# A change to a kernel

A Trainium2 kernel in raw Bass. Each change is traced through the code before it is run; then its result is given, and at the end why.

## The inputs

From the reference program:

~~~python
D_MODEL = 1024
BATCH = 1
SEQ = 2048
DEPTH = 1
CTX_LEN = 256
GRID_W = 64
MIX_W = D_MODEL
HEAD_DIM = 64
ATT_W = MIX_W // 2
HYENA_W = MIX_W - ATT_W
N_HEADS = ATT_W // HEAD_DIM
N_KV_HEADS = 2
GQA_GROUP = N_HEADS // N_KV_HEADS
KV_W = N_KV_HEADS * HEAD_DIM
ATT_SCALE = HEAD_DIM ** -0.5
WINDOW = 128
Q_BLOCK = 128
NEG_INF = -1e30
ROPE_THETA = 10000.0
ROPE_PAIRS = HEAD_DIM // 4
HYENA_ORDER = 2
HYENA_PROJ_W = (HYENA_ORDER + 1) * HYENA_W
HYENA_BANDS = 16
HYENA_EMB = 2 * HYENA_BANDS + 1
HYENA_FILTER_HIDDEN = 64
SHORT_CONV = 3
DECAY_TARGET = 1e-2
FAST_DECAY_PCT = 0.3
SLOW_DECAY_PCT = 1.5
K_OFF = ATT_W
V_OFF = ATT_W + KV_W
HY_OFF = ATT_W + 2 * KV_W
PROJ_W = HY_OFF + HYENA_PROJ_W
N_GROUPS = 4
EXPERTS_PER_GROUP = 8
N_EXPERTS = N_GROUPS * EXPERTS_PER_GROUP
EXPERT_HIDDEN = D_MODEL // 2
TOP_K = 2
MOE_BLOCK = 128
EPS = 1e-6
kernel_name = 'hymba_swa_hyena_hmoe_dit_block'
~~~

The reference program's inputs, by name, type and shape:

~~~text
x: float32 [1, 2048, 1024]
c: float32 [1, 1024]
ctx: float32 [1, 256, 1024]
c_ctx: float32 [1024]
ada_w: float32 [1, 1024, 6144]
ada_b: float32 [1, 6144]
norm1_w: float32 [1, 1024]
w_in: float32 [1, 1024, 2304]
q_norm_w: float32 [1, 64]
k_norm_w: float32 [1, 64]
attn_sink: float32 [1, 8]
hy_conv_w: float32 [1, 3, 1536]
hy_conv_b: float32 [1, 1536]
hy_w1: float32 [1, 33, 64]
hy_b1: float32 [1, 64]
hy_w2: float32 [1, 64, 64]
hy_b2: float32 [1, 64]
hy_w3: float32 [1, 64, 2048]
hy_sin_freq: float32 [1, 2, 64]
hy_skip: float32 [1, 2, 512]
group_norm_w: float32 [1, 1024]
w_out: float32 [1, 1024, 1024]
norm2_w: float32 [1, 1024]
router_g_w: float32 [1, 1024, 4]
router_g_b: float32 [1, 4]
router_e_w: float32 [1, 1024, 32]
router_e_b: float32 [1, 32]
exp_w1: float32 [1, 32, 1024, 512]
exp_w3: float32 [1, 32, 1024, 512]
exp_w2: float32 [1, 32, 512, 1024]
~~~

## The kernel

This version passes the check below. Parts that the changes do not touch are left out, as marked.

~~~python
from contextlib import ExitStack, contextmanager
import numpy as np
import concourse.bass as bass
from concourse import mybir
F32 = mybir.dt.float32
F32R = mybir.dt.float32r
I32 = mybir.dt.int32
U32 = mybir.dt.uint32
ALU = mybir.AluOpType
ACT = mybir.ActivationFunctionType
AX = mybir.AxisListType
P = 128
D = 1024
T = 2048
C = 256
KT = D // P
NT = T // P
HD = 64
NH, NKV = 8, 2
AW = 512
HW = 512
Q = 16
NE = 32
NG, EPG = 4, 8
FH = 512
EPS = 1e-6
SCALE = HD ** -0.5
NEG = -1e30
LANE = 128
NL = HW // LANE
NOWHERE = 4095
CAP = T
C_ADAB, C_N1, C_N2, C_GN, C_CW, C_CB, C_QN, C_KN, C_B1, C_B2, C_SF = 0, 48, 56, 64, 72, 108, 120, 121, 122, 123, 124
def constants():
# ... lines 35 to 117 left out
    k["pair_swap"] = (c[:, None] == (c[None, :] ^ 16)) * 1.0
    k["ident"] = np.eye(P)
# ... lines 120 to 130 stand in the diff
    out["token"] = (np.arange(P)[:, None] + P * np.arange(NT)[None]).astype(np.int32)
    return out
class Env:
    def __init__(self, nc, stack, inputs, debug=False):
        self.nc, self.stack, self.i, self.debug = nc, stack, inputs, debug
        self.sems = {}
    def sem(self, name):
        assert name not in self.sems
        self.sems[name] = self.nc.alloc_semaphore(name=name)
        return self.sems[name]
# ... lines 141 to 149 left out
    def sb(self, stack, name, shape, dt=F32):
        return stack.enter_context(self.nc.sbuf_tensor("sb_" + name, shape, dt))
    def ps(self, stack, name, shape, dt=F32):
        return stack.enter_context(self.nc.psum_tensor("ps_" + name, shape, dt))
# ... lines 154 to 158 left out
        self.eng, self.sem, self.n = eng, sem, 0
# ... lines 160 to 163 left out
    def wait(self, n=None):
        self.eng.wait_ge(self.sem, self.n if n is None else n)
def stage12(e, g):
    nc = e.nc
    steps = [(o, q) for q in range(Q) for o in range(2)]
    N = len(steps)
    NX = NT + 2
    CW = 384
    CHUNKS = T // 512
# ... lines 173 to 202 left out
        half = e.sb(st, "half", [P, 1])
# ... lines 204 to 206 left out
        tp = e.ps(st, "tp", [P, KT, P])
# ... lines 208 to 214 left out
        zeroed = e.sem("s1_zeroed")
# ... lines 216 to 268 left out
        tables = [
            (w3[0:64, :, :], w3_src[0]), (w3[64:, :, :], w3_src[1]),
            (fwd[:, :, :, :], i["dft_fwd"].rearrange("p (q r k) -> p q r k", q=Q, r=2)),
        ]
# ... lines 273 to 578 left out
def stage3(e, g):
    nc, i = e.nc, e.i
    PW = 256
    order = [2, 0, 1] + list(range(3, 9))
    CH = T // 512
    qk = [("k", 4, n) for n in range(CH)] + [("kc", 4, 0)] + [("q", ct, n) for ct in range(4) for n in range(CH)]
    hy = [(ct, n) for ct in range(12) for n in range(CH)]
    with e.stage() as st:
# ... lines 587 to 600 left out
        ld = e.sem("s3_tables_loaded")
# ... lines 602 to 619 left out
        dve = e.sem("s3_dve")
        zeroed = e.sem("s3_zeroed")
# ... lines 622 to 628 stand in the diff
            for n, pc in enumerate(order):
                if n >= 3:
                    sp.wait_ge(wdone, n - 2)
                src = i["w_in"][0, :, pc * PW:(pc + 1) * PW].rearrange("(k p) c -> p k c", p=P)
                sp.dma_start(w[:, n % 3, :, :], src).then_inc(ldw[n % 3], 16)
# ... lines 634 to 640 stand in the diff
                pc = order.index(ct // 2)
                pe.wait_ge(ldw[pc % 3], 16 * (pc // 3 + 1))
                if n >= 4:
                    pe.wait_ge(w_qw, n - 3)
                N = C if kind == "kc" else 512
# ... lines 646 to 653 left out
            def norm(n, kind):
                N = C if kind == "kc" else 512
# ... lines 656 to 659 left out
                pe.matmul(ap[:, b, 0:N], ones[:, :], sq[:, n % 2, 0:N], start=True, stop=True)
                pe.matmul(ap[:, b + 1, 0:N], swap[:, :], qw[:, n % 2, 0:N], start=True, stop=True).then_inc(aux, 1)
# ... lines 662 to 668 stand in the diff
                    for t in range(NV):
# ... lines 670 to 767 left out
        def _(ve):
# ... lines 769 to 778 left out
            for n, (kind, ct, c) in enumerate(qk):
                N = C if kind == "kc" else 512
# ... lines 781 to 799 left out
            for ct in range(12):
# ... lines 801 to 807 left out
                ch.wait()
                ch(ve.scalar_tensor_tensor(out=y[:, b, :], in0=u[:, b, 0:T], scalar=wc[0], in1=y[:, b, :],
                                           op0=ALU.mult, op1=ALU.add))
                ch.wait()
                ve.scalar_tensor_tensor(out=y[:, b, :], in0=u[:, b, 2:T + 2], scalar=wc[2], in1=y[:, b, :],
# ... lines 813 to 820 stand in the diff
                for h in range(2):
                    src = rot[HD * h:HD * h + HD, n % 2, 0:N]
                    if kind == "q":
# ... lines 824 to 830 stand in the diff
            pool.wait_ge(zeroed, 5)
def stage4(e, g):
    nc, i = e.nc, e.i
    jobs = [(2 * r + l, o) for r in range(NL // 2) for o in range(2) for l in range(2)]
    NJ = len(jobs)
# ... lines 836 to 851 left out
    with e.stage() as st:
# ... lines 853 to 858 left out
        sp_ = e.sb(st, "sp", [P, 4, 32, 32])
# ... lines 860 to 865 left out
        ld = e.sem("s4_forward_table_loaded")
# ... lines 867 to 1090 left out
            def copy(s, j, n, dst):
                u = use_of[s, j, n]
                if uses[u] != "a":
                    return
                act.wait_ge(r_mm, u + 1)
                act.copy(dst, by_step(rg[:, u % NB, :]) if s == "T2" else rg[:, u % NB, :]).then_inc(r_act, 1)
# ... lines 1097 to 1138 left out
        def _(ve):
            ch = Chain(ve, dve)
            def copy(s, j, n, dst):
                u = use_of[s, j, n]
                if uses[u] != "v":
                    return
                ve.wait_ge(r_mm, u + 1)
                ve.tensor_copy(dst, by_step(rg[:, u % NB, :]) if s == "T2" else rg[:, u % NB, :]).then_inc(r_dve, 1)
# ... lines 1147 to 1168 left out
            for j in range(NJ + 1):
                back, front = j >= 1, j + 1 < NJ
# ... lines 1171 to 1186 left out
        def _(pool):
# ... lines 1188 to 1195 left out
class Tile:
    def __init__(self, half, off):
        self.half, self.par = half + off // 2, off % 2
        self.n = 2 * half + off
    def back(self, k):
        return Tile(self.half, self.par - k)
def wait(eng, sem, value):
# ... lines 1203 to 1219 stand in the diff
    with e.stage() as st:
        with nc.sbuf_tensor("sb_raw_wo", [P, KT, D], F32) as wo:
            pass
        wol = e.sb(st, "wol", [P, KT, D], F32R)
        woh = e.sb(st, "woh", [P, KT, D], F32R)
# ... lines 1225 to 1231 stand in the diff
        ones = e.sb(st, "ones", [P, 1])
# ... lines 1233 to 1249 stand in the diff
        mixl = e.sb(st, "mixl", [P, KT, P], F32R)
        xr = [e.sb(st, f"xres{b}", [P, D]) for b in range(2)]
        x2 = [e.sb(st, f"x2_{b}", [P, D]) for b in range(2)]
        xn = [e.sb(st, f"xn2_{b}", [P, D]) for b in range(2)]
        h2T = e.sb(st, "h2T", [P, KT, P])
        lg = e.sb(st, "lg", [P, 2, NG + NE])
        gexp = e.sb(st, "gexp", [P, 2, NG])
        r4 = e.sb(st, "r4", [P, 2, 16])
        oh = e.sb(st, "oh", [P, 4, 8])
        powers = e.sb(st, "powers", [P, 3])
        selg = e.sb(st, "selg", [P, NG, EPG])
        pick = e.sb(st, "pick", [P, 2, 3, NE])
        pos = e.sb(st, "pos", [P, 2, NE])
# ... lines 1263 to 1276 stand in the diff
        filled = e.sem("s5_table_filled")
        ld_q = [e.sem(f"s5_queries_loaded{b}") for b in range(2)]
        ld_x = [e.sem(f"s5_rows_loaded{b}") for b in range(2)]
        qk = e.sem("s5_scores")
        sm = e.sem("s5_scores_masked")
        nmx = e.sem("s5_maximum")
        ex = e.sem("s5_exponentials")
        esn = e.sem("s5_sink_argument")
# ... lines 1285 to 1291 stand in the diff
        t1 = e.sem("s5_mixer_turned")
        t1v = e.sem("s5_mixer_turned_copied_v")
# ... lines 1294 to 1302 left out
        lgd = e.sem("s5_logits_copied")
        rt1 = e.sem("s5_experts_picked")
        gex = e.sem("s5_gate_exponentials")
# ... lines 1306 to 1311 left out
        ps = e.sem("s5_pool")
        ld_h = [e.sem(f"s5_hyena_rows_loaded{b}") for b in range(2)]
        n2d = e.sem("s5_residual_variance_inverted")
# ... lines 1315 to 1321 stand in the diff
                  (rb[:, 0:NG], i["router_g_b"][0].partition_broadcast(P)),
# ... lines 1323 to 1330 stand in the diff
                sp.dma_start(dst, src).then_inc(ld, 16)
            def step(t, scores, values, project, route, place):
# ... lines 1333 to 1342 stand in the diff
                if values:
                    wait(sp, res, t.n - 1)
                    sp.dma_start(xr[t.par][:, :], i["x"][0, bass.ds(t.n * P, P), :]).then_inc(ld_x[t.par], 16)
                if route:
                    b = t.back(2)
                    sp.wait_ge(res, b.n + 1)
                    sp.dma_start(e.out[0, bass.ds(b.n * P, P), :], x2[b.par][:, :]).then_inc(st_x[b.par], 16)
                    sp.wait_ge(xnd, b.n + 1)
                    sp.dma_start(g.xn_dram[bass.ds(b.n * P, P), :], xn[b.par][:, :]).then_inc(st_x[b.par], 16)
            pipeline(sp, step)
            for b in range(2):
                sp.wait_ge(st_x[b], 32 * (NT // 2))
        @block.gpsimd
        def _(pool):
            carry = g.carry
            pool.memset(fill, NOWHERE).then_inc(setup, 1)
# ... lines 1359 to 1393 stand in the diff
                    pool.wait_ge(sq2, b.n + 1)
                    pool.sem_inc(passed_p, 1)
                    do(pool.tensor_scalar(n2[:, 2:3], n2[:, 3:4], 1.0 / D, EPS, ALU.mult, ALU.add))
                    rsqrt(n2[:, 0:1], n2[:, 2:3], 1).then_inc(n2d, 1)
# ... lines 1398 to 1403 stand in the diff
                    pool.sem_inc(passed_p, 1)
                    do(pool.tensor_tensor(pxs[:, 0, :], pxs[:, 0, :], carry[:, :], ALU.add))
# ... lines 1406 to 1421 left out
                    pool.wait_ge(rec_ok, pl.n + 1)
                    pool.sem_inc(passed_p, 1)
                    for k in range(2):
                        pool.indirect_dma_start(g.table[0:NE * CAP, :],
# ... lines 1426 to 1509 stand in the diff
                if project:
                    pe.wait_ge(mxn, pj.n + 1)
                    for k in range(KT):
# ... lines 1513 to 1554 stand in the diff
                    wait(act, sqa, min(ro.n + 2, NT) if isinstance(ro.n, int) else ro.n + 2)
                    wait(act, xnd, ro.n)
                    act.activation(xn[ro.par][:, :], x2[ro.par][:, :], ACT.Square, accum_out=n2[:, 3:4]).then_inc(sq2, 1)
                head(1)
                head(2)
                if place:
                    act.wait_ge(rt1, pl.n + 1)
                    act.activation(gexp[:, pl.par, :], lg[:, pl.par, 0:NG], ACT.Exp, bias=r4[:, pl.par, 0:1],
                                   accum_out=r4[:, pl.par, 4:5])
                    act.activation(r4[:, pl.par, 5:6], r4[:, pl.par, 3:4], ACT.Exp).then_inc(gex, 1)
                head(3)
                head(4)
                if route:
                    act.wait_ge(t2, ro.n + 1)
                    wait(act, rt, ro.n)
                    for k in range(4, KT):
                        ins = act.activation(h2T[:, k, :], M[:, 1, (k % 4) * P:(k % 4 + 1) * P], ACT.Identity,
                                             bias=g.mods[:, 0, 24 + k:25 + k], scale=g.scale2[:, k:k + 1])
                    ins.then_inc(t2a, 1)
                head(5)
                head(6)
                if project:
                    act.wait_ge(t1, pj.n + 1)
# ... lines 1578 to 1583 stand in the diff
                if values:
                    act.wait_ge(att, t.n + 1)
                    act.wait_ge(ld_h[t.par], 16 * (t.half + 1))
# ... lines 1587 to 1589 left out
                    act.activation(mixn[:, 1, :], mix[t.par][:, 1, :], ACT.Square, accum_out=ms[:, t.par, 1:2]).then_inc(sqa, 1)
            pipeline(act, step)
        @block.vector
# ... lines 1593 to 1633 stand in the diff
                head(4)
                if route:
                    ve.wait_ge(t2, ro.n + 1)
                    wait(ve, rt, ro.n)
# ... lines 1638 to 1641 left out
                if place:
                    ve.wait_ge(px, pl.n + 1)
                    wait(ve, rec_ok, pl.n)
                    ve.tensor_copy(pxs[:, :, :], R[:, 64:192].rearrange("p (a b) -> p a b", a=2)[:, :, 0:NE]).then_inc(pxr, 1)
                head(5)
                head(6)
                if route:
                    ve.wait_ge(rt, ro.n + 1)
                    wait(ve, rec_ok, ro.n - 1)
                    ve.tensor_tensor(lg[:, ro.par, :], R[:, 0:NG + NE], rb[:, :], ALU.add).then_inc(lgd, 1)
                head(7)
                if project:
                    ve.wait_ge(t1a, pj.n + 1)
                    wait(ve, op, 2 * pj.n)
                    ve.tensor_tensor(mixl[:, :, :].rearrange("p k t -> p (k t)"), M[:, :, :].rearrange("p a b -> p (a b)"),
                                     mixh[:, :, :].rearrange("p k t -> p (k t)").bitcast(F32), ALU.subtract).then_inc(t1v, 1)
# ... lines 1658 to 1689 stand in the diff
    FT = FH // P
    PARTS = 4
    LOT = 32
# ... lines 1693 to 1698 left out
    with e.stage() as st:
# ... lines 1700 to 1720 left out
        lg = e.sb(st, "lot_gated", [P, 2, 2 * LOT])
# ... lines 1722 to 1727 left out
        ld = e.sem("s6_gate_row_loaded")
# ... lines 1729 to 1752 left out
        lgd = e.sem("s6_lot_gated")
# ... lines 1754 to 1761 left out
        passed = e.sem("s6_waits_passed")
# ... lines 1763 to 1803 left out
            def do(ins):
                ins.then_inc(cnt0, 1)
                ve.wait_ge(cnt0, 1)
                ve.sem_clear(cnt0)
# ... lines 1808 to 2094 left out
def program(nc, inputs, out, debug=False):
    with ExitStack() as stack:
# ... lines 2097 to 2099 left out
        g.cols = e.sb(stack, "cols", [P, P])
# ... lines 2101 to 2103 left out
        g.ident = e.sb(stack, "ident", [P, P])
        g.filt_dram = e.dram("filt", [2, NL, Q, 2, P, LANE])
        g.gate_dram = e.dram("gate", [2 * D])
        g.hy_dram = e.dram("hy_in", [3, T, HW])
        mid = stack.enter_context(ExitStack())
        g.hT = mid.enter_context(nc.sbuf_tensor("sb_hT", [P, KT, T], F32, side="right"))
        g.hcT = mid.enter_context(nc.sbuf_tensor("sb_hcT", [P, KT, C], F32, side="right"))
        stage12(e, g)
# ... lines 2112 to 2118 stand in the diff
        g.hyo_dram = e.dram("hy_out", [T, HW])
        stage4(e, g)
        g.xn_dram = e.dram("xn", [T, D])
# ... lines 2122 to 2142 left out
~~~

## The check

Each version is built for the chip and then run in the instruction-level simulator with its race detector on. The run must end, and the outputs must be finite and agree with the reference within bounds. A version can fail by a data race, a semaphore race, a deadlock, NaN or inf, wrong values, a read of memory that it has not written, or a refusal by the build. The simulator fills memory that was never written with NaN and refuses most reads of bytes that still belong to an earlier tile.

## Change 1, to the kernel above

~~~diff
--- before.py
+++ after.py
@@ -120,11 +120,10 @@
     k["upper"] = (c[:, None] < c[None, :]) * 1.0
     qi, kj = np.arange(P)[:, None], np.arange(3 * P)[None, :] - P
     band = np.where(np.abs(kj - qi) <= P, 0.0, NEG)
-    k["mask"] = np.concatenate([np.zeros((P, C)), band], axis=1)
-    kb = np.zeros((1, NKV, C + T + 2 * P))
-    kb[:, :, C:C + P] = NEG
-    kb[:, :, C + P + T:] = NEG
-    k["key_bias"] = kb.reshape(1, -1)
+    masks = np.stack([np.concatenate([np.zeros((P, C)), band], axis=1)] * 3, axis=1)
+    masks[:, 0, C:C + P] = NEG
+    masks[:, 2, C + 2 * P:] = NEG
+    k["mask"] = masks.reshape(P, -1)
     k["rank8"] = np.broadcast_to(8.0 - np.arange(8)[None], (P, 8))
     k["slot0"] = np.broadcast_to(float(CAP) * np.arange(NE)[None], (P, NE))
     out = {n: np.ascontiguousarray(v, dtype=np.float32) for n, v in k.items()}
@@ -622,7 +621,7 @@
         mod_v = e.sem("s3_modulated_v")
         mod_a = e.sem("s3_modulated_a")
         NV, NQ = NT + 2, len(qk)
-        kpos = {"k": lambda n: C + P + 512 * n, "kc": lambda n: 0}
+        keys = {"k": lambda c: (slice(0, HD), P + 512 * c), "kc": lambda c: (slice(HD, 2 * HD), 0)}
         block = st.enter_context(nc.Block())
         @block.sync
         def _(sp):
@@ -634,7 +633,6 @@
                 if n == 0:
                     for dst, src in ((ones, "head_ones"), (swap, "pair_swap"), (cos, "rope_cos"), (sin, "rope_sin")):
                         sp.dma_start(dst[:, :], i[src]).then_inc(ld, 16)
-                    sp.dma_start(g.kT[HD:HD + 1, :, :].rearrange("p a t -> p (a t)"), i["key_bias"]).then_inc(ld, 16)
         @block.tensor
         def _(pe):
             def product(n, kind, ct, c):
@@ -662,7 +660,7 @@
             for n, (kind, ct, c) in enumerate(qk):
                 product(n, kind, ct, c)
                 if n == 1:
-                    pe.wait_ge(ld, 16 * 5)
+                    pe.wait_ge(ld, 16 * 4)
                 if n >= 1:
                     norm(n - 1, qk[n - 1][0])
                 if n == 4:
@@ -813,8 +811,8 @@
                                         op0=ALU.mult, op1=ALU.add).then_inc(conv, 1)
         @block.gpsimd
         def _(pool):
-            pool.memset(g.kT[0:HD, :, C:C + P], 0.0).then_inc(zeroed, 1)
-            pool.memset(g.kT[0:HD, :, C + P + T:], 0.0).then_inc(zeroed, 1)
+            pool.memset(g.kT[0:HD, :, 0:P], 0.0).then_inc(zeroed, 1)
+            pool.memset(g.kT[0:HD, :, P + T:], 0.0).then_inc(zeroed, 1)
             for n, (kind, ct, c) in enumerate(qk):
                 N = C if kind == "kc" else 512
                 pool.wait_ge(rotd, n + 1)
@@ -824,7 +822,8 @@
                         dst = g.q_dram[4 * c:4 * c + 4, :, 2 * ct + h, :].rearrange("b d t -> d b t")
                         src = src.rearrange("p (b t) -> p b t", t=P)
                     else:
-                        dst = g.kT[0:HD, h, kpos[kind](c):kpos[kind](c) + N]
+                        part, at = keys[kind](c)
+                        dst = g.kT[part, h, at:at + N]
                     pool.dma_start(dst, src).then_inc(st_q[n % 2], 16)
             for b in range(2):
                 pool.wait_ge(st_q[b], 32 * ((len(qk) - b + 1) // 2))
@@ -1203,17 +1202,8 @@
     if not (isinstance(value, int) and value <= 0):
         eng.wait_ge(sem, value)
 def pipeline(eng, step):
-    step(Tile(0, -1), True, False, False, False, False)
-    step(Tile(0, 0), True, True, False, False, False)
-    step(Tile(0, 1), True, True, True, False, False)
-    step(Tile(0, 2), True, True, True, True, False)
-    with eng.Fori(1, NT // 2 - 1) as j:
-        for off in (1, 2):
-            step(Tile(j, off), True, True, True, True, True)
-    step(Tile(0, NT - 1), False, True, True, True, True)
-    step(Tile(0, NT), False, False, True, True, True)
-    step(Tile(0, NT + 1), False, False, False, True, True)
-    step(Tile(0, NT + 2), False, False, False, False, True)
+    for n in range(-1, NT + 3):
+        step(Tile(0, n), n + 1 < NT, 0 <= n < NT, 0 <= n - 1 < NT, 0 <= n - 2 < NT, 0 <= n - 3)
 def stage5(e, g):
     nc, i = e.nc, e.i
     KEYS = C + 3 * P
@@ -1225,7 +1215,7 @@
         rw = e.sb(st, "rw", [P, KT, NG + NE])
         rb = e.sb(st, "rb", [P, NG + NE])
         g1 = e.sb(st, "g1row", [P, D])
-        mask = e.sb(st, "mask", [P, KEYS])
+        mask = e.sb(st, "mask", [P, 3, KEYS])
         nsink = e.sb(st, "nsink", [P, NH])
         sink = e.sb(st, "sink", [P, NH])
         upper = e.sb(st, "upper", [P, P])
@@ -1233,17 +1223,18 @@
         rank8 = e.sb(st, "rank8", [P, 8])
         slot0 = e.sb(st, "slot0", [P, NE])
         token = e.sb(st, "token", [P, NT], I32)
-        qb = [e.sb(st, f"qb{b}", [HD + 1, NH, P]) for b in range(2)]
-        pr = [e.sb(st, f"pr{b}", [P, NH, KEYS]) for b in range(2)]
-        fill = pr[1][:, :, :].rearrange("p a b -> p (a b)")[:, 0:(NE * CAP + P) * 2 // P].bitcast(I32)
+        qb = [e.sb(st, f"qb{b}", [2 * HD, NH, P]) for b in range(2)]
+        pr = e.sb(st, "pr", [P, NH, KEYS])
+        pt = e.sb(st, "pt", [P, NH * 5, P])
+        ot = e.sb(st, "ot", [P, NH // 2, P])
+        fill = pt[:, :, :].rearrange("p a b -> p (a b)")[:, 0:(NE * CAP + P) * 2 // P].bitcast(I32)
         mx = e.sb(st, "mx", [P, 2, NH])
         nm = e.sb(st, "nm", [P, 2, NH])
         rsum = e.sb(st, "rsum", [P, 2, NH])
         esk = e.sb(st, "esk", [P, 2, NH])
-        pt = e.sb(st, "pt", [P, 2, KEYS])
         mix = [e.sb(st, f"mix{b}", [P, 2, HW]) for b in range(2)]
         ms = e.sb(st, "ms", [P, 2, 2])
-        nw = e.sb(st, "nw", [P, 3, 2])
+        nw = e.sb(st, "nw", [P, 2, 2])
         n2 = e.sb(st, "n2", [P, 4])
         mixn = e.sb(st, "mixn", [P, 2, HW])
         mixh = e.sb(st, "mixh", [P, KT, P], F32R)
@@ -1263,14 +1254,14 @@
         pxs = e.sb(st, "pxs", [P, 2, NE])
         idx = e.sb(st, "idx", [P, 2, 2], I32)
         rec = e.sb(st, "rec", [P, 2, 2, 2], I32)
-        S = e.ps(st, "S", [P, 2, 512])
+        S = e.ps(st, "S", [P, 2 * 512])
         PT = e.ps(st, "PT", [P, 2, 512])
-        O = e.ps(st, "O", [P, NH, HD])
+        OT = e.ps(st, "OT", [P, 2, 2, P])
         M = e.ps(st, "M", [P, 2, 512])
         R = e.ps(st, "R", [P, 512])
         ld = e.sem("s5_tables_loaded")
         ld_later = e.sem("s5_later_tables_loaded")
-        wo_w = e.sem("s5_w_out_weighted")
+        ld_wo = e.sem("s5_w_out_loaded")
         wo_hi = e.sem("s5_w_out_high")
         wo_lo = e.sem("s5_w_out_low")
         setup = e.sem("s5_set_up")
@@ -1285,7 +1276,11 @@
         eso = e.sem("s5_sink_exponential")
         tp = e.sem("s5_exponentials_turned")
         tc = e.sem("s5_turned_copied")
-        pv = e.sem("s5_head_values")
+        pv = e.sem("s5_values_product")
+        otc = e.sem("s5_values_copied")
+        ott = e.sem("s5_values_turned")
+        mxr = e.sem("s5_mixer_rstd")
+        picked = e.sem("s5_picks_ready")
         att = e.sem("s5_attention_scaled")
         sqa = e.sem("s5_mixer_squares")
         mxn = e.sem("s5_mixer_normalised")
@@ -1315,7 +1310,7 @@
         passed = e.sem("s5_waits_passed_v")
         passed_p = e.sem("s5_waits_passed_p")
         block = st.enter_context(nc.Block())
-        tables = [(mask[:, :], i["mask"]), (sink[:, :], i["attn_sink"][0].partition_broadcast(P))]
+        tables = [(mask[:, :, :], i["mask"].rearrange("p (a k) -> p a k", a=3)), (sink[:, :], i["attn_sink"][0].partition_broadcast(P))]
         later = [
                   (upper[:, :], i["upper"]), (rank8[:, :], i["rank8"]), (slot0[:, :], i["slot0"]),
                   (token[:, :], i["token"]),
@@ -1323,8 +1318,9 @@
                   (rb[:, NG:], i["router_e_b"][0].partition_broadcast(P)),
                   (rw[:, :, 0:NG], i["router_g_w"][0].rearrange("(k p) n -> p k n", p=P)),
                   (rw[:, :, NG:], i["router_e_w"][0].rearrange("(k p) n -> p k n", p=P)),
-                  (g1[:, :], g.gate_dram[0:D].partition_broadcast(P)),
-                  (wo[:, :, :], i["w_out"][0].rearrange("(k p) n -> p k n", p=P))]
+                  (g1[:, :], g.gate_dram[0:D].partition_broadcast(P))]
+        order = [4 * (p % 2) + p // 2 for p in range(NH)]
+        turns = [(0, 1), (2,), (3,), (4,), (5, 6), (7,), (8,), (9,)]
         @block.sync
         def _(sp):
             for dst, src in tables:
@@ -1333,10 +1329,12 @@
                 if scores:
                     b = t.back(-1)
                     wait(sp, qk, 8 * (b.n - 1))
-                    sp.dma_start(qb[b.par][0:HD, :, :], g.q_dram[bass.ds(b.n, 1)].rearrange("a d h t -> (a d) h t"))\
-                      .then_inc(ld_q[b.par], 16)
+                    for part in (slice(0, HD), slice(HD, 2 * HD)):
+                        sp.dma_start(qb[b.par][part, :, :], g.q_dram[bass.ds(b.n, 1)].rearrange("a d h t -> (a d) h t"))\
+                          .then_inc(ld_q[b.par], 16)
                     wait(sp, mxn, b.n - 1)
                     if isinstance(b.n, int) and b.n == 0:
+                        sp.dma_start(wo[:, :, :], i["w_out"][0].rearrange("(k p) n -> p k n", p=P)).then_inc(ld_wo, 16)
                         for dst, src in later:
                             sp.dma_start(dst, src).then_inc(ld_later, 16)
                     sp.dma_start(mix[b.par][:, 1, :], g.hyo_dram[bass.ds(b.n * P, P), :]).then_inc(ld_h[b.par], 16)
@@ -1359,35 +1357,15 @@
             pool.memset(carry[:, :], 0.0).then_inc(setup, 1)
             pool.memset(powers[:, 0:1], -1.0).then_inc(setup, 1)
             pool.memset(powers[:, 1:3], -0.5).then_inc(setup, 1)
-            pool.wait_ge(setup, 8)
+            pool.wait_ge(setup, 6)
             pool.dma_start(g.table.rearrange("(p a) c -> p (a c)", p=P), fill).then_inc(filled, 16)
             pool.wait_ge(filled, 16)
-            pool.wait_ge(ld_later, 16 * len(later))
-            for k in range(KT):
-                pool.tensor_scalar(wo[:, k, :], wo[:, k, :], g.cols[:, C_GN + k:C_GN + k + 1], None, ALU.mult)\
-                    .then_inc(wo_w, 1)
-            pool.wait_ge(wo_w, KT)
-            for k in range(0, KT, 2):
-                part = slice(k, k + 2)
-                pool.tensor_copy(woh[:, part, :], wo[:, part, :]).then_inc(wo_hi, 1)
-                pool.wait_ge(wo_hi, k // 2 + 1)
-                pool.tensor_tensor(wol[:, part, :], wo[:, part, :], woh[:, part, :].bitcast(F32), ALU.subtract).then_inc(wo_lo, 1)
             def do(ins):
                 ins.then_inc(ps, 1)
                 pool.wait_ge(ps, 1)
                 pool.sem_clear(ps)
             def rsqrt(y, v, n):
                 return pool.tensor_tensor(y, v, powers[:, 1:1 + n], ALU.pow)
-            def largest(out, x, n):
-                do(pool.tensor_scalar(out, x[:, 0:1], x[:, 1:2], x[:, 2:3], ALU.max, ALU.max))
-                for k in range(3, n - 1, 2):
-                    do(pool.tensor_scalar(out, out, x[:, k:k + 1], x[:, k + 1:k + 2], ALU.max, ALU.max))
-                do(pool.tensor_scalar(out, out, x[:, n - 1:n], None, ALU.max))
-            def one_hot(out, x, m, n, col):
-                do(pool.tensor_scalar(out, x, m, None, ALU.is_equal))
-                do(pool.tensor_tensor(out, out, rank8[:, 0:n], ALU.mult))
-                largest(col, out, n)
-                do(pool.tensor_scalar(out, out, col, None, ALU.is_equal))
             def step(t, scores, values, project, route, place):
                 if route:
                     b = t.back(2)
@@ -1398,6 +1376,14 @@
                 if place:
                     pl = t.back(3)
                     b = pl.par
+                    pool.wait_ge(rt1, pl.n + 1)
+                    pool.sem_inc(passed_p, 1)
+                    do(pool.tensor_tensor(r4[:, b, 3:4], r4[:, b, 2:3], r4[:, b, 1:2], ALU.subtract))
+                    for k in range(2):
+                        do(pool.tensor_tensor(pick[:, b, k, :].rearrange("p (a c) -> p a c", a=NG),
+                                              oh[:, 0, 0:NG].unsqueeze(2).broadcast_to([P, NG, EPG]),
+                                              oh[:, 1 + k, :].unsqueeze(1).broadcast_to([P, NG, EPG]), ALU.mult))
+                    pool.tensor_tensor(pick[:, b, 2, :], pick[:, b, 0, :], pick[:, b, 1, :], ALU.add).then_inc(picked, 1)
                     pool.wait_ge(pxr, pl.n + 1)
                     wait(pool, sc[b], 32 * pl.half)
                     pool.wait_ge(gex, pl.n + 1)
@@ -1426,84 +1412,84 @@
                                                 bass.IndirectOffsetOnAxis(ap=idx[:, b, k:k + 1], axis=0),
                                                 rec[:, b, k, :], None, bounds_check=NE * CAP - 1,
                                                 oob_is_err=True).then_inc(sc[b], 16)
-                if route:
-                    rb_ = t.back(2)
-                    b = rb_.par
-                    pool.wait_ge(lgd, rb_.n + 1)
+                if values:
+                    pool.wait_ge(sqa, t.n + 1)
                     pool.sem_inc(passed_p, 1)
-                    c = r4[:, b, :]
-                    largest(c[:, 1:2], lg[:, b, 0:NG], NG)
-                    do(pool.tensor_scalar(c[:, 0:1], c[:, 1:2], -1.0, None, ALU.mult))
-                    one_hot(oh[:, 0, 0:NG], lg[:, b, 0:NG], c[:, 1:2], NG, c[:, 9:10])
-                    do(pool.tensor_tensor(selg[:, :, :], lg[:, b, NG:].rearrange("p (a c) -> p a c", a=NG),
-                                          oh[:, 0, 0:NG].unsqueeze(2).broadcast_to([P, NG, EPG]), ALU.mult))
-                    do(pool.tensor_tensor(selg[:, 0:2, :], selg[:, 0:2, :], selg[:, 2:4, :], ALU.add))
-                    do(pool.tensor_tensor(oh[:, 3, :], selg[:, 0, :], selg[:, 1, :], ALU.add))
-                    largest(c[:, 1:2], oh[:, 3, :], EPG)
-                    one_hot(oh[:, 1, :], oh[:, 3, :], c[:, 1:2], EPG, c[:, 9:10])
-                    do(pool.tensor_scalar(oh[:, 2, :], oh[:, 1, :], -3e38, None, ALU.mult))
-                    do(pool.tensor_tensor(oh[:, 3, :], oh[:, 2, :], oh[:, 3, :], ALU.add))
-                    largest(c[:, 2:3], oh[:, 3, :], EPG)
-                    one_hot(oh[:, 2, :], oh[:, 3, :], c[:, 2:3], EPG, c[:, 9:10])
-                    do(pool.tensor_tensor(c[:, 3:4], c[:, 2:3], c[:, 1:2], ALU.subtract))
-                    for k in range(2):
-                        do(pool.tensor_tensor(pick[:, b, k, :].rearrange("p (a c) -> p a c", a=NG),
-                                              oh[:, 0, 0:NG].unsqueeze(2).broadcast_to([P, NG, EPG]),
-                                              oh[:, 1 + k, :].unsqueeze(1).broadcast_to([P, NG, EPG]), ALU.mult))
-                    pool.tensor_tensor(pick[:, b, 2, :], pick[:, b, 0, :], pick[:, b, 1, :], ALU.add).then_inc(rt1, 1)
+                    do(pool.tensor_scalar(nw[:, 1, :], ms[:, t.par, :], 1.0 / HW, EPS, ALU.mult, ALU.add))
+                    rsqrt(nw[:, 0, :], nw[:, 1, :], 2).then_inc(mxr, 1)
             pipeline(pool, step)
             for b in range(2):
                 pool.wait_ge(sc[b], 32 * (NT // 2))
         @block.tensor
         def _(pe):
-            pe.wait_ge(setup, 8)
+            pe.wait_ge(setup, 6)
             def step(t, scores, values, project, route, place):
                 nx, pj, ro, pl = t.back(-1), t.back(1), t.back(2), t.back(3)
-                def head(h):
+                def head(p):
+                    if values:
+                        for c in turns[p]:
+                            pe.wait_ge(ex, 8 * t.n + (4 * c + 3) // 5 + 1)
+                            if c == 1:
+                                wait(pe, att, t.n)
+                            else:
+                                wait(pe, tc, 10 * t.n + (c - 1 if c else 0))
+                            for a in range(4):
+                                at = 4 * c + a
+                                ins = pe.transpose(PT[:, (t.par + c) % 2, a * P:(a + 1) * P],
+                                                   pr[:, at // 5, (at % 5) * P:(at % 5 + 1) * P], g.ident[:, :])
+                            ins.then_inc(tp, 1)
                     if scores:
-                        if h == 0:
-                            pe.wait_ge(ld_q[nx.par], 16 * (nx.half + 1))
-                        wait(pe, sm, 8 * nx.n + h)
-                        q = qb[nx.par][:, h, :]
+                        if p == 0:
+                            pe.wait_ge(ld_q[nx.par], 32 * (nx.half + 1))
+                        wait(pe, sm, 8 * nx.n + p)
+                        h = order[p]
                         kv = h // 4
-                        pe.matmul(S[:, 0, 0:C], q, g.kT[:, kv, 0:C], start=True, stop=True)
-                        pe.matmul(S[:, 0, C:512], q, g.kT[:, kv, bass.ds(nx.n * P + C, 2 * P)], start=True, stop=True)
-                        pe.matmul(S[:, 1, 0:P], q, g.kT[:, kv, bass.ds(nx.n * P + C + 2 * P, P)],
-                                  start=True, stop=True).then_inc(qk, 1)
-                    if values:
-                        pe.wait_ge(ex, 8 * t.n + h + 1)
-                        wait(pe, tc, 8 * t.n + h)
-                        for a in range(5):
-                            ins = pe.transpose(PT[:, a // 4, (a % 4) * P:(a % 4 + 1) * P],
-                                               pr[t.par][:, h, a * P:(a + 1) * P], g.ident[:, :])
-                        ins.then_inc(tp, 1)
-                        if h > 0:
-                            head_values(h - 1)
-                def head_values(h):
-                    kv = h // 4
-                    pe.wait_ge(tc, 8 * t.n + h + 1)
-                    if h == 0:
-                        wait(pe, att, t.n)
+                        pe.matmul(S[:, 512 - C:512], qb[nx.par][HD:2 * HD, h, :], g.kT[HD:2 * HD, kv, 0:C],
+                                  start=True, stop=True)
+                        pe.matmul(S[:, 512:512 + 3 * P], qb[nx.par][0:HD, h, :],
+                                  g.kT[0:HD, kv, bass.ds(nx.n * P, 3 * P)], start=True, stop=True).then_inc(qk, 1)
+                def tile_values(half):
+                    pe.wait_ge(tc, 10 * t.n + 5 * half + 5)
+                    if half == 0:
+                        wait(pe, otc, t.n)
                     for a in range(5):
-                        v = g.v[:, a, kv * HD:(kv + 1) * HD] if a < 2 else \
-                            g.v[:, bass.ds(t.n + a, 1), kv * HD:(kv + 1) * HD].rearrange("p a d -> p (a d)")
-                        ins = pe.matmul(O[:, h, :], pt[:, h % 2, a * P:(a + 1) * P], v,
-                                        start=(a == 0), stop=(a == 4), skip_group_check=True)
+                        for kv in range(2):
+                            v = g.v[:, a, kv * HD:(kv + 1) * HD] if a < 2 else \
+                                g.v[:, t.n + a, kv * HD:(kv + 1) * HD]
+                            x = pt[:, :, :].rearrange("p (h k a) t -> p k a h t", h=4, k=2)[:, kv, a, 2 * half:2 * half + 2, :]
+                            ins = pe.matmul(OT[kv * HD:(kv + 1) * HD, half, :, :], v, x, start=(a == 0), stop=(a == 4),
+                                            skip_group_check=True)
                     ins.then_inc(pv, 1)
-                for h in range(5):
-                    head(h)
+                def turn_values():
+                    pe.wait_ge(otc, t.n + 1)
+                    pe.wait_ge(tc, 10 * t.n + 9)
+                    for a in range(4):
+                        ins = pe.transpose(PT[:, t.par, a * P:(a + 1) * P], ot[:, a, :], g.ident[:, :])
+                    ins.then_inc(ott, 1)
+                def project_half(half):
+                    cs = slice(half * 512, (half + 1) * 512)
+                    for k in range(KT):
+                        pe.matmul(M[:, half, :], mixh[:, k, :], woh[:, k, cs], start=(k == 0), stop=False)
+                        pe.matmul(M[:, half, :], mixh[:, k, :], wol[:, k, cs], start=False, stop=False)
+                        ins = pe.matmul(M[:, half, :], mixl[:, k, :], woh[:, k, cs], start=False, stop=(k == KT - 1))
+                    ins.then_inc(op, 1)
+                for p in range(4):
+                    head(p)
                 if route:
                     pe.wait_ge(xnd, ro.n + 1)
                     for k in range(KT):
                         ins = pe.transpose(M[:, k // 4, (k % 4) * P:(k % 4 + 1) * P],
                                            xn[ro.par][:, k * P:(k + 1) * P], g.ident[:, :])
                     ins.then_inc(t2, 1)
+                if values:
+                    tile_values(0)
+                head(4)
                 if place:
-                    pe.wait_ge(rt1, pl.n + 1)
+                    pe.wait_ge(picked, pl.n + 1)
                     pe.matmul(R[:, 64:64 + NE], upper[:, :], pick[:, pl.par, 2, :], start=True, stop=True)
                     pe.matmul(R[:, 128:128 + NE], ones[:, :].broadcast_to([P, P]), pick[:, pl.par, 2, :], start=True, stop=True).then_inc(px, 1)
-                for h in range(5, 7):
-                    head(h)
+                for p in range(5, 7):
+                    head(p)
                 if route:
                     pe.wait_ge(t2v, ro.n + 1)
                     pe.wait_ge(t2a, ro.n + 1)
@@ -1513,42 +1499,47 @@
                         ins = pe.transpose(M[:, k // 4, (k % 4) * P:(k % 4 + 1) * P],
                                            mixn[:, k // 4, (k % 4) * P:(k % 4 + 1) * P], g.ident[:, :])
                     ins.then_inc(t1, 1)
+                head(7)
                 if route:
                     if place:
                         pe.wait_ge(pxr, pl.n + 1)
                     for k in range(KT):
                         ins = pe.matmul(R[:, 0:NG + NE], h2T[:, k, :], rw[:, k, :], start=(k == 0), stop=(k == KT - 1))
                     ins.then_inc(rt, 1)
-                head(7)
                 if values:
-                    head_values(7)
+                    tile_values(1)
                 if project and isinstance(t.n, int) and t.n == 1:
                     pe.wait_ge(ld_later, 16 * len(later))
-                    pe.wait_ge(wo_lo, KT // 2)
+                    pe.wait_ge(wo_lo, KT)
                 if project:
                     pe.wait_ge(t1v, pj.n + 1)
-                    for half in range(2):
-                        cs = slice(half * 512, (half + 1) * 512)
-                        for k in range(KT):
-                            pe.matmul(M[:, half, :], mixh[:, k, :], woh[:, k, cs], start=(k == 0), stop=False)
-                            pe.matmul(M[:, half, :], mixh[:, k, :], wol[:, k, cs], start=False, stop=False)
-                            ins = pe.matmul(M[:, half, :], mixl[:, k, :], woh[:, k, cs], start=False, stop=(k == KT - 1))
-                        ins.then_inc(op, 1)
+                    project_half(0)
+                if values:
+                    turn_values()
+                if project:
+                    project_half(1)
             pipeline(pe, step)
         @block.scalar
         def _(act):
             def step(t, scores, values, project, route, place):
                 nx, pj, ro, pl = t.back(-1), t.back(1), t.back(2), t.back(3)
-                def head(h):
+                def head(p):
                     if values:
-                        act.wait_ge(tp, 8 * t.n + h + 1)
-                        wait(act, pv, 8 * t.n + h - 1)
-                        act.copy(pt[:, h % 2, 0:512], PT[:, 0, :])
-                        act.copy(pt[:, h % 2, 512:KEYS], PT[:, 1, 0:P]).then_inc(tc, 1)
+                        if p == 0 and isinstance(t.n, int) and t.n == 0:
+                            act.wait_ge(filled, 16)
+                        for c in turns[p]:
+                            act.wait_ge(tp, 10 * t.n + c + 1)
+                            act.copy(pt[:, 4 * c:4 * c + 4, :].rearrange("p a t -> p (a t)"), PT[:, (t.par + c) % 2, :])\
+                               .then_inc(tc, 1)
                     if scores:
-                        act.wait_ge(nmx, 8 * nx.n + h + 1)
-                        act.activation(pr[nx.par][:, h, :], pr[nx.par][:, h, :], ACT.Exp, bias=nm[:, nx.par, h:h + 1],
-                                       scale=SCALE, accum_out=rsum[:, nx.par, h:h + 1]).then_inc(ex, 1)
+                        act.wait_ge(nmx, 8 * nx.n + p + 1)
+                        act.activation(pr[:, p, :], pr[:, p, :], ACT.Exp, bias=nm[:, nx.par, p:p + 1],
+                                       scale=SCALE, accum_out=rsum[:, nx.par, p:p + 1]).then_inc(ex, 1)
+                    if values and isinstance(t.n, int) and t.n == 0:
+                        if p == 0:
+                            act.wait_ge(ld_wo, 16)
+                        act.activation(woh[:, p, :], wo[:, p, :], ACT.Identity, scale=g.cols[:, C_GN + p:C_GN + p + 1])\
+                           .then_inc(wo_hi, 1)
                 head(0)
                 if route:
                     act.wait_ge(res, ro.n + 1)
@@ -1578,6 +1569,10 @@
                     wait(act, op, 2 * pj.n)
                     act.copy(mixh[:, :, :].rearrange("p k t -> p (k t)"), M[:, :, :].rearrange("p a b -> p (a b)")).then_inc(t1a, 1)
                 head(7)
+                if values:
+                    act.wait_ge(pv, 2 * t.n + 2)
+                    act.copy(ot[:, :, :].rearrange("p a t -> p (a t)"), OT[:, :, :, :].rearrange("p a b t -> p (a b t)"))\
+                       .then_inc(otc, 1)
                 if scores:
                     act.wait_ge(esn, nx.n + 1)
                     act.activation(esk[:, nx.par, :], esk[:, nx.par, :], ACT.Exp).then_inc(eso, 1)
@@ -1593,41 +1588,76 @@
         def _(ve):
             ve.wait_ge(ld, 16 * len(tables))
             ve.memset(ones[:, :], 1.0).then_inc(setup, 1)
-            for b in range(2):
-                ve.memset(qb[b][HD:HD + 1, :, :], 1.0).then_inc(setup, 1)
             ve.tensor_scalar(nsink[:, :], sink[:, :], -1.0, None, ALU.mult).then_inc(setup, 1)
-            ve.wait_ge(setup, 8)
+            ve.wait_ge(setup, 6)
             def do(ins):
                 ins.then_inc(dve, 1)
                 ve.wait_ge(dve, 1)
                 ve.sem_clear(dve)
             def step(t, scores, values, project, route, place):
                 nx, pj, ro, pl = t.back(-1), t.back(1), t.back(2), t.back(3)
-                def head(h):
+                def head(p):
                     if scores:
-                        ve.wait_ge(qk, 8 * nx.n + h + 1)
-                        wait(ve, tp, 8 * (nx.n - 2) + h + 1)
+                        edge = 1
+                        if isinstance(nx.n, int):
+                            edge = 0 if nx.n == 0 else 2 if nx.n == NT - 1 else 1
+                        ve.wait_ge(qk, 8 * nx.n + p + 1)
                         ve.sem_inc(passed, 1)
-                        ve.tensor_tensor_reduce(out=pr[nx.par][:, h, :], in0=S[:, :, :].rearrange("p a b -> p (a b)")[:, 0:KEYS],
-                                                in1=mask[:, :], scale=1.0, scalar=-3e38, op0=ALU.add, op1=ALU.max,
-                                                accum_out=mx[:, nx.par, h:h + 1]).then_inc(sm, 1)
-                        ve.wait_ge(sm, 8 * nx.n + h + 1)
-                        ve.tensor_scalar(nm[:, nx.par, h:h + 1], mx[:, nx.par, h:h + 1], -SCALE, nsink[:, h:h + 1],
-                                         ALU.mult, ALU.min).then_inc(nmx, 1)
+                        ve.tensor_tensor_reduce(out=pr[:, p, :], in0=S[:, 512 - C:512 + 3 * P],
+                                                in1=mask[:, edge, :], scale=1.0, scalar=-3e38, op0=ALU.add, op1=ALU.max,
+                                                accum_out=mx[:, nx.par, p:p + 1]).then_inc(sm, 1)
+                        ve.wait_ge(sm, 8 * nx.n + p + 1)
+                        ve.tensor_scalar(nm[:, nx.par, p:p + 1], mx[:, nx.par, p:p + 1], -SCALE,
+                                         nsink[:, order[p]:order[p] + 1], ALU.mult, ALU.min).then_inc(nmx, 1)
+                    if values and isinstance(t.n, int) and t.n == 0:
+                        ve.wait_ge(wo_hi, p + 1)
+                        ve.scalar_tensor_tensor(out=wol[:, p, :], in0=wo[:, p, :], scalar=g.cols[:, C_GN + p:C_GN + p + 1],
+                                                in1=woh[:, p, :].bitcast(F32), op0=ALU.mult, op1=ALU.subtract).then_inc(wo_lo, 1)
+                def one_hot(out, x, m, n):
+                    do(ve.scalar_tensor_tensor(out=out, in0=x, scalar=m, in1=rank8[:, 0:n], op0=ALU.is_equal, op1=ALU.mult))
+                    do(ve.tensor_reduce(out=r4[:, pl.par, 9:10], in_=out, axis=AX.X, op=ALU.max))
+                    return ve.tensor_scalar(out, out, r4[:, pl.par, 9:10], None, ALU.is_equal)
+                def pick_group():
+                    x, c = lg[:, pl.par, 0:NG], r4[:, pl.par, :]
+                    ve.wait_ge(lgd, pl.n + 1)
+                    wait(ve, picked, pl.n)
+                    ve.sem_inc(passed, 1)
+                    do(ve.tensor_reduce(out=c[:, 1:2], in_=x, axis=AX.X, op=ALU.max))
+                    do(ve.tensor_scalar(c[:, 0:1], c[:, 1:2], -1.0, None, ALU.mult))
+                    do(one_hot(oh[:, 0, 0:NG], x, c[:, 1:2], NG))
+                def pick_first():
+                    c = r4[:, pl.par, :]
+                    do(ve.tensor_tensor(selg[:, :, :], lg[:, pl.par, NG:].rearrange("p (a c) -> p a c", a=NG),
+                                        oh[:, 0, 0:NG].unsqueeze(2).broadcast_to([P, NG, EPG]), ALU.mult))
+                    do(ve.tensor_tensor(selg[:, 0:2, :], selg[:, 0:2, :], selg[:, 2:4, :], ALU.add))
+                    do(ve.tensor_tensor(oh[:, 3, :], selg[:, 0, :], selg[:, 1, :], ALU.add))
+                    do(ve.tensor_reduce(out=c[:, 1:2], in_=oh[:, 3, :], axis=AX.X, op=ALU.max))
+                    do(one_hot(oh[:, 1, :], oh[:, 3, :], c[:, 1:2], EPG))
+                def pick_second():
+                    c = r4[:, pl.par, :]
+                    do(ve.scalar_tensor_tensor(out=oh[:, 3, :], in0=oh[:, 1, :], scalar=-3e38, in1=oh[:, 3, :],
+                                               op0=ALU.mult, op1=ALU.add))
+                    do(ve.tensor_reduce(out=c[:, 2:3], in_=oh[:, 3, :], axis=AX.X, op=ALU.max))
+                    one_hot(oh[:, 2, :], oh[:, 3, :], c[:, 2:3], EPG).then_inc(rt1, 1)
                 def residual(tile, half):
                     cs = slice(half * 512, (half + 1) * 512)
                     ve.wait_ge(op, 2 * tile.n + half + 1)
                     do(ve.tensor_tensor(x2[tile.par][:, cs], M[:, half, :], g1[:, cs], ALU.mult))
                     return ve.tensor_tensor(x2[tile.par][:, cs], x2[tile.par][:, cs], xr[tile.par][:, cs], ALU.add)
-                if values and isinstance(t.n, int) and t.n == 0:
-                    ve.wait_ge(filled, 16)
                 if values and isinstance(t.n, int) and t.n == 1:
                     ve.wait_ge(ld_later, 16 * len(later))
                 head(0)
                 if route:
                     residual(ro, 1).then_inc(res, 1)
-                for h in range(1, 4):
-                    head(h)
+                if place:
+                    pick_group()
+                head(1)
+                if place:
+                    pick_first()
+                head(2)
+                if place:
+                    pick_second()
+                head(3)
                 if route:
                     ve.wait_ge(n2d, ro.n + 1)
                     ve.tensor_scalar(xn[ro.par][:, :], x2[ro.par][:, :], n2[:, 0:1], None, ALU.mult).then_inc(xnd, 1)
@@ -1658,32 +1688,28 @@
                 if scores:
                     wait(ve, att, nx.n - 1)
                     ve.wait_ge(nmx, 8 * nx.n + 8)
-                    ve.tensor_tensor(esk[:, nx.par, :], sink[:, :], nm[:, nx.par, :], ALU.add).then_inc(esn, 1)
+                    ve.tensor_tensor(esk[:, nx.par, :].rearrange("p (h k) -> p h k", k=2),
+                                     sink[:, :].rearrange("p (k h) -> p h k", k=2),
+                                     nm[:, nx.par, :].rearrange("p (h k) -> p h k", k=2), ALU.add).then_inc(esn, 1)
                 if values:
                     ve.wait_ge(eso, t.n + 1)
-                    ve.wait_ge(pv, 8 * t.n + 8)
                     wait(ve, mxn, t.n - 1)
                     do(ve.tensor_tensor(rsum[:, t.par, :], rsum[:, t.par, :], esk[:, t.par, :], ALU.add))
                     do(ve.reciprocal(rsum[:, t.par, :], rsum[:, t.par, :]))
-                    ve.tensor_tensor(mix[t.par][:, 0, :].rearrange("p (h d) -> p h d", h=NH), O[:, :, :],
-                                     rsum[:, t.par, :].unsqueeze(2).broadcast_to([P, NH, HD]), ALU.mult).then_inc(att, 1)
-                if values:
-                    ve.wait_ge(sqa, t.n + 1)
-                    do(ve.tensor_scalar(nw[:, 2, :], ms[:, t.par, :], 1.0 / HW, EPS, ALU.mult, ALU.add))
-                    y, c, v = nw[:, 0, :], nw[:, 1, :], nw[:, 2, :]
-                    do(ve.tensor_scalar(y.bitcast(I32), v.bitcast(I32), -0.5, float(0x5F3759DF), ALU.mult, ALU.add))
-                    for _ in range(3):
-                        do(ve.tensor_tensor(c, y, y, ALU.mult))
-                        do(ve.tensor_tensor(c, c, v, ALU.mult))
-                        do(ve.tensor_scalar(c, c, -0.5, 1.5, ALU.mult, ALU.add))
-                        do(ve.tensor_tensor(y, y, c, ALU.mult))
-                    wait(ve, t1, t.n)
-                    ve.tensor_scalar(mixn[:, 0, :], mix[t.par][:, 0, :], nw[:, 0, 0:1], None, ALU.mult)
-                    ve.tensor_scalar(mixn[:, 1, :], mix[t.par][:, 1, :], nw[:, 0, 1:2], None, ALU.mult).then_inc(mxn, 1)
+                    ve.wait_ge(ott, t.n + 1)
+                    ve.tensor_tensor(mix[t.par][:, 0, :].rearrange("p (k h d) -> p h k d", k=2, h=4),
+                                     PT[:, t.par, :].rearrange("p (h k d) -> p h k d", h=4, k=2),
+                                     rsum[:, t.par, :].rearrange("p (h k) -> p h k", k=2).unsqueeze(3).broadcast_to([P, 4, 2, HD]),
+                                     ALU.mult).then_inc(att, 1)
                 if project:
                     ve.wait_ge(ld_x[pj.par], 16 * (pj.half + 1))
                     wait(ve, st_x[pj.par], 32 * pj.half)
                     do(residual(pj, 0))
+                if values:
+                    ve.wait_ge(mxr, t.n + 1)
+                    wait(ve, t1, t.n)
+                    ve.tensor_scalar(mixn[:, 0, :], mix[t.par][:, 0, :], nw[:, 0, 0:1], None, ALU.mult)
+                    ve.tensor_scalar(mixn[:, 1, :], mix[t.par][:, 1, :], nw[:, 0, 1:2], None, ALU.mult).then_inc(mxn, 1)
             pipeline(ve, step)
 def stage6(e, g):
     nc, i = e.nc, e.i
@@ -2112,7 +2138,7 @@
         g.q_dram = e.dram("q", [NT + 1, HD, NH, P])
         g.carry = e.sb(stack, "carry", [P, NE])
         att = stack.enter_context(ExitStack())
-        g.kT = e.sb(att, "kT", [HD + 1, NKV, C + T + 2 * P])
+        g.kT = e.sb(att, "kT", [2 * HD, NKV, T + 2 * P])
         g.v = e.sb(att, "v", [P, NT + 4, NKV * HD])
         stage3(e, g)
         mid.close()
~~~

### Trace

1. Hunks in diff order.
 - constants: `mask` becomes three masks side by side, [128, 1920]; `key_bias` is dropped.
 - stage3: the `kpos` table becomes `keys`; the key_bias DMA on `ld` is removed; the PE wait on `ld` goes 5 to 4; the `kT` pads move to 0:P and P+T:; the context keys go to partitions 64..127, columns 0:256.
 - `pipeline`: fully unrolled, n = -1..18.
 - stage5 tiles: `mask` gets 3 slices, `qb` 128 partitions, `pr` one buffer, `pt` [P,40,P], `ot` is new, `fill` aliases `pt`, `nw` is [P,2,2].
 - PSUM: `S` flat, `OT` replaces `O`. Semaphores: `ld_wo`, `otc`, `ott`, `mxr`, `picked` are new; `wo_w` goes.
 - sync: queries load twice, 32 per tile; `wo` loads on `ld_wo`.
 - gpsimd: the w_out split and the picking leave; `r4[...,3:4]`, `pick` and the mixer rstd are computed there.
 - tensor: chunked transposes, a transposed values product, turned-back values, the order of projections.
 - scalar: chunk copies, `woh`, the `ot` copy.
 - vector: edge masks, `wol`, group and expert picking, attention scaling from `PT`.
 - program: the `kT` shape.

2. Space per partition. `pr` goes 40960 to 20480, `pt` 5120 to 20480, `ot` +2048, `mask` 2560 to 7680, `kT` 20480 to 18432. The sum is -20480+15360+2048+5120-2048 = 0, and `nw` loses 8 bytes. PSUM: S 2, PT 2, OT 2*2*128*4 = 2048 bytes = 1, M 2, R 1, so 8 banks. It fits.

3. Setup count. Pool has four memsets (`fill`, `carry`, two on `powers`), vector has `ones` and `nsink`: 6. All printed waits say 6.

4. Keys. Lower half: zero 0:128, keys at 128+512c up to 2176, zero 2176:2304. Tile 0 reads 0:384, tile 15 reads 1920:2304, all written. The upper half is read only at 0:256, which `kc` writes. Edge masks 0 and 2 cover exactly the zero pads. Whether the left-out vector lines of stage 3 wait on `ld` cannot be seen.

5. Scores. `S[:, 256:512]` lies in bank 0 and `S[:, 512:896]` in bank 1, 384 columns. The two use different row groups but different banks, so the row-tile collision named in the Trainium skill's PSUM page does not arise. The increment sits on the second; the TensorE page states that matmuls complete in program order. `ld_q` reaches 32*(half+1). Closed.

6. Does the single `pr` get overwritten early? Vector writes `pr[:, p, :]` for nx after `qk >= 8*nx.n+p+1`. Position p holds blocks 5p..5p+4. Before score 0, chunks 0,1 cover blocks 0..7; before score 3, chunk 4 reaches 19; before score 4, chunks 5,6 reach 27; before score 7, chunk 9 reaches 39. Each position is fully turned before its `qk`. Closed by `turns` and PE completion order.

7. `PT` banks. Chunk c in bank (par+c)%2 waits for `tc >= 10t+c-1`, the copy of chunk c-2. Chunk 0 waits for 10t, the last tile's chunk 9. Chunk 1 waits for `att >= t`, the reader of the turned values. `turn_values` takes bank par after `tc >= 10t+9`, chunk 8 copied. All orders hold.

8. `OT`. Half 0 needs blocks 0..19, `tc` 10t+5; half 1 needs 10t+10. kv 0 and kv 1 write partitions 0..63 and 64..127, separate quadrants, so `start` of one leaves the other's bits. Half 1's `start` clears bits after half 0 is finished, and the data stays. `otc` guards the next tile. `pt` is rewritten by scalar only after its own wait `pv >= 2t+2`. Position 2h+k is head 4k+h, which matches `order`, and `esk` and `att` use the same rearrangement.

9. w_out. `wo` and `wol` share addresses, since `sb_raw_wo` is released at once. Scalar reads `wo[:, p]` after `ld_wo`; vector rewrites the same slice in place after `wo_hi >= p+1`. PE waits `wo_lo >= 8`. `fill` in `pt` is guarded by scalar's `filled` wait. Good.

10. Picking, tile pl. Vector writes `c[:, 1:2]`, `c[:, 0:1]`, `c[:, 2:3]` and `oh`, then `rt1` comes from the last `one_hot`. The next tile's `oh` writes wait for `picked >= pl.n`. That closes reuse of `oh`.

11. Who writes `r4[:, b, 3:4]`? Formerly Pool, `c[:, 3:4]`, ahead of the instruction that incremented `rt1`. Now Pool does `pool.wait_ge(rt1, pl.n + 1)` and then `do(pool.tensor_tensor(r4[:, b, 3:4], r4[:, b, 2:3], r4[:, b, 1:2], ALU.subtract))`. The write therefore follows `rt1`.

12. Who reads it? Scalar, in lines no hunk alters: `act.wait_ge(rt1, pl.n + 1)`, the `gexp` activation, then `act.activation(r4[:, pl.par, 5:6], r4[:, pl.par, 3:4], ACT.Exp).then_inc(gex, 1)`. Does something else order it? Pool's signal after the write is `picked`, awaited by PE and vector, not here. `head(2)` on scalar waits only on `tp` and `nmx` before this, for other tiles. Scalar's next waits come after the read. Pool's wait on `gex` points the opposite way. For pl = 0 in step n = 3, both Pool's write and scalar's read are released by the same `rt1 = 1`, with nothing between them. The same holds for every tile through 15.

13. Could the read be met as unwritten bytes? At pl 0 and 1 the column has no earlier writer in the printed lines, so a scalar engine running ahead would read bytes that nothing has yet written through `r4`. The `gexp` activation gives Pool some time, so the value may well be right; the order is missing in either case.

14. Mixer rstd: Pool waits `sqa`, writes `nw`, signals `mxr`; vector waits `mxr` before `mixn`. Pool's next write of `nw[:, 0]` follows `sqa` of t+1, which scalar issues after `att` of t+1, behind vector's `mixn` of t. Nothing fails here.

15. Weighing. The only fault found is the unordered write and read of `r4[:, b, 3:4]` between Pool and scalar, present on every schedule from step 3. A read of unwritten data is only possible by timing; the race detector should name the pair. Forecast: a data race.

Verdict before the run: it fails with a data race (chance of passing: 4 in 100).

### Result

The version failed with a data race.

~~~text
RaceCondition: Single-core race (core 0)
WRITE(sb_r4) without proper synchronization with prior op READ(sb_r4) which is Activation instruction #759, but this WRITE is only synchronized with Activation instructions through #753.
Prior Instruction I-12842 : ACT Activation out=[dt.float32@sb_r4_set+5:[[32, 128], [1, 1]]] in=[dt.float32@sb_r4_set+3:[[32, 128], [1, 1]], 0, 1, 0] func=ActivationFunctionType.Exp  update:S[s5_gate_exponentials]++1
Current Instruction I-8246 :  PL TensorTensor out=[dt.float32@sb_r4_set+3:[[32, 128], [1, 1]]] in=[dt.float32@sb_r4_set+2:[[32, 128], [1, 1]], dt.float32@sb_r4_set+1:[[32, 128], [1, 1]]] op=AluOpType.subtract  update:S[s5_pool]++1
~~~

## Trying a fix

Steps 11 and 12 found it: READ is scalar's I-12842 on column 3 of `sb_r4` (#759); WRITE is Pool's I-8246, synchronized only through #753. The difference must precede `rt1`; vector holds both operands in `pick_second`, so it belongs there.

~~~diff
--- before.py
+++ after.py
@@ -1379,5 +1379,4 @@
                     pool.wait_ge(rt1, pl.n + 1)
                     pool.sem_inc(passed_p, 1)
-                    do(pool.tensor_tensor(r4[:, b, 3:4], r4[:, b, 2:3], r4[:, b, 1:2], ALU.subtract))
                     for k in range(2):
                         do(pool.tensor_tensor(pick[:, b, k, :].rearrange("p (a c) -> p a c", a=NG),
@@ -1639,4 +1638,5 @@
                                                op0=ALU.mult, op1=ALU.add))
                     do(ve.tensor_reduce(out=c[:, 2:3], in_=oh[:, 3, :], axis=AX.X, op=ALU.max))
+                    do(ve.tensor_tensor(c[:, 3:4], c[:, 2:3], c[:, 1:2], ALU.subtract))
                     one_hot(oh[:, 2, :], oh[:, 3, :], c[:, 2:3], EPG).then_inc(rt1, 1)
                 def residual(tile, half):
~~~

Vector finishes the difference inside `do` before the instruction that increments `rt1`, so scalar's read is ordered. For reuse two tiles later, vector's `picked` wait follows Pool's `gex` wait for the earlier tile. No count or space changes: `do` clears `dve` each time, and `picked` still counts once per tile. The remaining risk is a second fault, hidden so far, in the reordered attention or in left-out lines; the printed orders recount cleanly. Chance of passing: 85 in 100.

The patched version passed the check.

The run confirms that with the difference taken on vector ahead of `rt1` the check passes; the patched version was not run on a chip. The patch cures the fault, since scalar's existing wait now covers the write. It gives up only the subtract on Pool: vector does one more operation, and the rest of the change stays. The difference did not have to precede `rt1`: by the printed lines, scalar could instead wait before the Exp for `picked`, which Pool raises after its subtract has finished.

## Why change 1 failed

The rule that decides the case: a wait on a semaphore orders a reader behind what was done before the increment, and not behind what another engine does after passing the same wait. The Trainium skill's architecture page says that engines run independently and order only through semaphores, so a chip could also exponentiate a stale or unwritten value.

In the kernel before the change, Pool took the difference under `do`, and only a later instruction of Pool raised `rt1`. Scalar's wait therefore covered the column it read.

The trace in hindsight. The forecast before the run was right, and steps 11 and 12 decided it. The result settles the doubt of step 13, whether Pool's write would land in time: in the reported run the read came first. Whether it read unwritten bytes is not shown, since the tile number is missing. Step 4 left one point open, the left-out waits on `ld` in stage 3; the patched version passed, which agrees with there being no fault there. The trace named no second fault, and the runs showed none.

To carry over. When a write comes to stand behind the semaphore increment that used to announce it, check every unchanged reader that waits on that semaphore, and see which signal now covers each value it reads.
